# A change to a kernel

A Trainium2 kernel in raw Bass. Each change is traced through the code before it is run; then its result is given, and at the end why.

## The inputs

From the reference program:

~~~python
D_MODEL = 2048
BATCH = 1
SEQ = 256
DEPTH = 1
DEC_BATCH = 8
DEC_SEQ = 1
PAST_LEN = 2048
PAGE_SIZE = 128
A_GROUPS = 8
A_GROUP_DIM = D_MODEL // 16
A_WIDTH = A_GROUPS * A_GROUP_DIM
CHUNK = 128
B_HEADS = 8
B_HEAD_K = 128
B_HEAD_V = D_MODEL // 16
B_KW = B_HEADS * B_HEAD_K
B_VW = B_HEADS * B_HEAD_V
HGRN_CHUNK = 64
N_EXPERTS = 16
N_EXPERT_GROUPS = 4
EXPERTS_PER_GROUP = N_EXPERTS // N_EXPERT_GROUPS
TOP_K = 2
D_FF = D_MODEL // 2
ALPHA = (2.0 * DEPTH) ** 0.25
BETA = (8.0 * DEPTH) ** -0.25
LN_EPS = 1e-5
IN_COLS = 2 * A_WIDTH + 2 * B_KW + 2 * B_VW + 2 * D_MODEL
kernel_name = "hybrid_sgu_hgrn2_grouped_moe_deepnorm_step"
_drawn_inputs = setup_inputs
def setup_inputs(seed: int = 0) -> dict:
    key = jax.random.key(seed)
    ks = jax.random.split(key, 24)
    f32 = jnp.float32
    def nrm(k, shape, scale):
        return scale * jax.random.normal(k, shape, f32)
    return {
        "x_prompt": nrm(ks[0], (BATCH, SEQ, D_MODEL), 1.0),
        "x_sample": nrm(ks[1], (DEC_BATCH, DEC_SEQ, D_MODEL), 1.0),
        "state_hgrn": nrm(ks[2], (DEPTH, DEC_BATCH, B_HEADS, B_HEAD_K, B_HEAD_V), 0.5),
        "w_in": nrm(ks[3], (DEPTH, D_MODEL, IN_COLS), D_MODEL ** -0.5),
        "sgu_ln_g": 1.0 + nrm(ks[4], (DEPTH, A_WIDTH), 0.02),
        "sgu_ln_b": nrm(ks[5], (DEPTH, A_WIDTH), 0.02),
        "w_s": nrm(ks[6], (DEPTH, A_GROUPS, CHUNK, CHUNK), CHUNK ** -0.5),
        "b_s": 1.0 + nrm(ks[7], (DEPTH, A_GROUPS, CHUNK), 0.1),
        "lb_logits": nrm(ks[8], (DEPTH, B_KW), 0.5),
        "hgrn_norm_g": 1.0 + nrm(ks[9], (DEPTH, B_VW), 0.02),
        "w_out_a": nrm(ks[10], (DEPTH, A_WIDTH, D_MODEL), BETA * A_WIDTH ** -0.5),
        "w_out_b": nrm(ks[11], (DEPTH, B_VW, D_MODEL), BETA * B_VW ** -0.5),
        "w_o": nrm(ks[12], (DEPTH, D_MODEL, D_MODEL), BETA * D_MODEL ** -0.5),
        "ln1_g": 1.0 + nrm(ks[13], (DEPTH, D_MODEL), 0.02),
        "ln1_b": nrm(ks[14], (DEPTH, D_MODEL), 0.02),
        "router_w": nrm(ks[15], (D_MODEL, N_EXPERTS), D_MODEL ** -0.5),
        "router_b": nrm(ks[16], (N_EXPERTS,), 0.01),
        "w_gate": nrm(ks[17], (DEPTH, N_EXPERTS, D_MODEL, D_FF), D_MODEL ** -0.5),
        "w_up": nrm(ks[18], (DEPTH, N_EXPERTS, D_MODEL, D_FF), D_MODEL ** -0.5),
        "w_down": nrm(ks[19], (DEPTH, N_EXPERTS, D_FF, D_MODEL), BETA * D_FF ** -0.5),
        "ln2_g": 1.0 + nrm(ks[20], (DEPTH, D_MODEL), 0.02),
        "ln2_b": nrm(ks[21], (DEPTH, D_MODEL), 0.02),
    }
def setup_inputs(seed=0):
    import zlib
    import numpy as np
    out = dict(_drawn_inputs(seed))
    spreads = {}
    factors = {'sgu_ln_g': 22.142,
     'sgu_ln_b': 21.312,
     'hgrn_norm_g': 23.339,
     'ln2_g': 23.55,
     'ln2_b': 22.71,
     'router_b': 2.805,
     'b_s': 4.107}
    for name, (base, spread) in spreads.items():
        noise = np.random.default_rng([zlib.crc32(name.encode()), seed]).standard_normal(out[name].shape)
        drawn = base * np.exp(spread * noise) if base else spread * noise
        out[name] = __import__('jax').numpy.asarray(drawn.astype(out[name].dtype))
    for name, factor in factors.items():
        out[name] = (out[name] * factor).astype(out[name].dtype)
    return out
~~~

## The kernel

This version passes the check below. Parts that the changes do not touch are left out, as marked.

~~~python
from contextlib import ExitStack
import numpy as np
import concourse.bass as bass
from concourse import mybir
F32 = mybir.dt.float32
F32R = mybir.dt.float32r
I32 = mybir.dt.int32
ALU = mybir.AluOpType
ACT = mybir.ActivationFunctionType
AX = mybir.AxisListType
P = 128
D = 2048
NP_ = 256
NS = 8
T = NP_ + NS
KD = D // P
H = 8
# ... lines 18 to 33 left out
N_IN = 80
N_OUT = 32
Q_OUT = N_OUT // 2
QUANTA = N_IN + Q_OUT + KD
QW = KD * P
UNITS = 24
W_FREE = 0
ONCE = 10
UNIT_ORDER = [(0, p, q) for p in (0, 1) for q in range(4)] + [(1, 0, 0)] + [(0, 2, q) for q in range(4)] + [(1, p, q) for p in range(3) for q in range(4) if (p, q) != (0, 0)]
LEVELS = 8
N_SC = 9
WARM_UP = 15
CUTS = (0, 2, 4, 6, 8, 10, 13, 16)
CHUNKS = len(CUTS) - 1
KEEP_WARM = 20
FIRST = 3
BLK = 32
NEAR = 6
def start_of(name):
# ... lines 53 to 61 left out
def build(nc, x_t, w_in, ws_t, w00, b_s, lng, lnb, lbl, normg, state, woa, wob, wo, ln1g, ln1b, rw, rb,
          wg, wu, wd, ln2g, ln2b, y, st_p, st_s, v_s):
    with ExitStack() as ctx:
        def sem(name):
            return ctx.enter_context(nc.semaphore(name))
# ... lines 67 to 97 left out
        def hi_of(q):
            if FIRST <= q < FIRST + 2:
                return w_early[q - FIRST][:, :]
            return w_hi[q % 3 if q < N_IN + Q_OUT else q % 2]
        raw_early = reg_uv[:, 2 * HT:2 * HT + QW]
        lo_early = parts("lo_early", [P, QW], uv_b + 4 * 2 * HT)
        first_raw = low_words[:, 0:FIRST * QW].rearrange("p (k n) -> p k n", k=KD)
        lo_first = parts("lo_first", [P, FIRST * QW], low_b)[:, :].rearrange("p (k n) -> p k n", k=KD)
        def raw_of(q):
            return raw_early if q == FIRST + 1 else raw_w[q % 4]
        def lo_of(q):
            return lo_early[:, :] if q == FIRST + 1 else w_lo[q % 4][:, :]
        def chunk(buf, c):
# ... lines 111 to 118 stand in the diff
        x_hi = parts("x_hi", [P, KD, T], xt_b)
        y_parts = parts("y_parts", [P, 2, 2, H, T], high_b)
        m_hi = parts("m_hi", [P, KD, T], pk_b)
        m_lo = parts("m_lo", [P, KD, T], qg_b)
        def fm(region, at, tiles):
            return region[:, at:at + tiles * T].rearrange("p (k t) -> p k t", t=T)
        vi = fm(reg_uv, 0, H)
        z = reg_uv[:, HT:HT + H * NP_].rearrange("p (k t) -> p k t", t=NP_)
# ... lines 127 to 131 left out
        qf = fm(reg_qg, 0, H)
        gf = fm(reg_qg, HT, H)
        raw_x = fm(reg_uv, 0, KD)
        up = high[:, :, :].rearrange("p a b -> p (a b)")
        scum = up[:, 0:2048].rearrange("p (k t) -> p k t", t=NP_)
        sc = up[:, 2048:4096].rearrange("p (h a t) -> p h a t", a=2, t=P)
        scx = up[:, 4096:5120].rearrange("p (h t) -> p h t", t=P)
        itm = up[:, 5120:8192].rearrange("p (a c) -> p a c", c=W)
        vtm = up[:, 8192:11264].rearrange("p (a c) -> p a c", c=W)
        wsm = up[:, 11264:12288].rearrange("p (g t) -> p g t", t=P)
        mask = up[:, 12288:13312].rearrange("p (l t) -> p l t", t=P)
        near_mask = up[:, 13056:13056 + NEAR * BLK].rearrange("p (l t) -> p l t", t=BLK)
        near = up[:, 4096:4096 + 2 * H * BLK].rearrange("p (h a t) -> p h a t", a=2, t=BLK)
# ... lines 145 to 150 stand in the diff
        v_dram = nc.dram_tensor("sample_v", [H, NS, P], F32, kind="Internal").ap()
        x1 = reg_uv[:, 3 * HT - 3 * D:3 * HT].rearrange("p (a c) -> p a c", c=D)
        gain_rows = reg_uv[:, 0:P]
        gain_fm = reg_uv[:, P:P + 2 * KD].rearrange("p (a k) -> p a k", a=2)
        def natural(tt, rows, c):
            return x1[rows, tt, 512 * c:512 * c + 512].rearrange("t (w p) -> t p w", w=4)
# ... lines 157 to 178 left out
        ident, _ = place("ident", [P, P])
        ones, _ = place("ones", [P, P])
        before = reg_qg[:, 2 * D:2 * D + P]
# ... lines 182 to 184 left out
        def take(n):
            a = at[0]
            at[0] += n
            return small[:, a:a + n]
        eps = take(1)
        lbw = take(4 * H).rearrange("p (a h) -> p a h", h=H)
        omlb = take(H)
        ngain = take(H)
        w00b = take(H)
        stat = take(90).rearrange("p (a n s) -> p a n s", a=3, s=6)
        mv = take(3 * 4).rearrange("p (a s) -> p a s", s=4)
        nm = take(3)
        spare = take(3)
        iota_far = take(CAP)
        iota_i = take(CAP).bitcast(I32)
        order = take(EG * EG).rearrange("p (e f) -> p e f", f=EG)
        ecol = take(E)
        b64 = take(4)
        valid = take(3)
        fqk = take(3 * H * NS).rearrange("p (a h b) -> p a h b", a=3, b=NS)
# ... lines 205 to 215 stand in the diff
        def rtake(n):
            a = rat[0]
            rat[0] += n
            return rt[:, a:a + n]
        def t3(n=E):
            return rtake(3 * n).rearrange("p (a e) -> p a e", a=3)
        rw_fm, rwb = (up[:, 15360 + KD * E * a:15360 + KD * E * (a + 1)].rearrange("p (k e) -> p k e", e=E) for a in range(2))
        ln1_fm = up[:, 15360 + 2 * KD * E:15360 + 2 * KD * E + 2 * KD].rearrange("p (a k) -> p a k", a=2)
        rwg = pick[:, 0:2, :, :].rearrange("p a b s -> p (a b s)").rearrange("p (k e) -> p k e", e=E)
        wsum, bsum, rbw = (low_end[:, E * a:E * (a + 1)] for a in range(3))
        lg_fm = rtake(T)
# ... lines 227 to 250 left out
        psum = [ctx.enter_context(nc.psum_tensor(f"bank{b}", [P, 512], F32)) for b in range(8)]
        x_in = [sem(f"x_in{q}") for q in range(CHUNKS - 1)]; side_in = sem("side_in"); par_in = sem("par_in"); ws_ready = sem("ws_ready"); ln1_in = sem("ln1_in"); router_in = sem("router_in")
        landed = [sem(f"landed{s}") for s in range(8)]
        w_used = sem("w_used"); once_in = {7: sem("once_in7"), 9: sem("once_in9")}
        x_in.append(once_in[7])
        first_in = [sem(f"first_in{c}") for c in range(CHUNKS - 1)] + [once_in[9]]; first_hi = sem("first_hi"); first_lo = sem("first_lo")
        raw_in = [sem(f"raw_in{s}") for s in range(4)]; hi_ready = sem("hi_ready"); lo_ready = sem("lo_ready")
        xh_ready = sem("xh_ready"); xl_ready = sem("xl_ready"); yh_ready = sem("yh_ready"); yl_ready = sem("yl_ready")
        m_sum = sem("m_sum"); mh_ready = sem("mh_ready"); ml_ready = sem("ml_ready"); x_again_in = sem("x_again_in")
        consts = sem("consts"); warm = sem("warm"); pool_chain = sem("pool_chain")
        gemm = sem("gemm"); act_evac = sem("act_evac"); dve_evac = sem("dve_evac")
        lb_exp = sem("lb_exp"); lb_sub = sem("lb_sub")
        f_ready = sem("f_ready"); logf = sem("logf"); k_ready = sem("k_ready")
        i_tr = sem("i_tr"); i_ev = sem("i_ev"); v_tr = sem("v_tr"); v_ev = sem("v_ev")
# ... lines 265 to 271 stand in the diff
        upper_free = sem("upper_free"); outs = sem("outs"); vs_out = sem("vs_out")
        h_tr = sem("h_tr"); h_ev = sem("h_ev"); l_var = sem("l_var"); l_std = sem("l_std"); l_shift = sem("l_shift"); x1_ready = sem("x1_ready"); res_mm = sem("res_mm"); res_ev = sem("res_ev")
        rw_ready = sem("rw_ready"); sums_mm = sem("sums_mm"); sums_ready = sem("sums_ready"); raw_mm = sem("raw_mm"); raw_ev = sem("raw_ev"); lg_mm = sem("lg_mm"); r_max = sem("r_max"); r_exp = sem("r_exp")
        sel_ready = sem("sel_ready"); rank_mm = sem("rank_mm"); count_mm = sem("count_mm"); plan_ready = sem("plan_ready")
        picked = sem("picked"); g_mm = sem("g_mm"); g_ev = sem("g_ev")
# ... lines 277 to 283 stand in the diff
        LEVEL_AT = [I0 + 4, V0 + 1, V0 + 5, V0 + 10, V0 + 15, V0 + 18, V0 + 21, V0 + 24]
        KFIN_AT, STATE_AT = GA0 + 2, GA0 + 4
        SAMPLE_AT = STATE_AT + 1
        PROD_AT = SAMPLE_AT + 2
        OUT_AT = PROD_AT + 2
        assert PROD_AT + H <= GB0
        SGU_AT = OUT_AT + H - 1
# ... lines 291 to 295 left out
        def _(sp):
            for c in range(CHUNKS):
                col = TILE_COL[0] * P
                sp.dma_start(first_raw[:, CUTS[c]:CUTS[c + 1], :], w_in[P * CUTS[c]:P * CUTS[c + 1], col:col + FIRST * P].rearrange("(k p) n -> p k n", p=P)).then_inc(first_in[c], 16)
# ... lines 300 to 303 left out
            def first_unit(m):
                sp.dma_start(ring_slot(first_slot(m)), weights((0, 1), m)).then_inc(landed[first_slot(m)], 16)
            def once_unit(m):
                sp.dma_start(once[m], weights((0, 1), m)).then_inc(once_in[m], 16)
            for q in range(FIRST, QUANTA):
                if q >= FIRST + 2:
                    sp.wait_ge(gemm, max(FIRST, tiles_done(q - 4)))
                if q < N_IN:
                    col = TILE_COL[q] * P
                    src, kk = w_in[:, col:col + P], KD
                elif q < N_IN + Q_OUT:
                    j = (q - N_IN) // 2
                    src, kk = (woa, wob)[(q - N_IN) % 2][:, 2 * P * j:2 * P * (j + 1)], H
# ... lines 317 to 328 stand in the diff
                if j >= 4 and j % 2 == 0 and j <= 12:
                    sp.wait_ge(gemm, N_IN + N_OUT)
                    first_unit(j // 2 - 2)
            for m in (5, 6, 8):
                sp.wait_ge(gemm, N_IN + N_OUT + KD - {5: 2, 6: 1, 8: 0}[m])
                first_unit(m)
            sp.wait_ge(raw_mm, 1)
            once_unit(7)
            once_unit(9)
            def expert_pair(i, experts, first=False, last=False):
                for m in range(ONCE if first else 0, UNITS):
# ... lines 340 to 343 left out
                    sp.wait_ge(w_used, i * UNITS + (W_FREE + m - back + 1))
                    if last and m >= UNITS - 4:
                        q = m % 4
                        src = wd[experts[1], :, 512 * q:512 * q + 512].rearrange("(k p) n -> p k n", p=P)
                        if m < UNITS - 1:
                            sp.dma_start(by_block(ring_slot(s)), src).then_inc(landed[s], 16)
                        else:
                            sp.dma_start(by_block(ring_slot(s))[:, 0:4, :], src[:, 0:4, :]).then_inc(landed[s], 16)
                            sp.dma_start(by_block(ring_slot(s))[:, 4:8, :], src[:, 4:8, :]).then_inc(half_in, 16)
                    else:
                        sp.dma_start(ring_slot(s), weights(experts, m)).then_inc(landed[s], 16)
# ... lines 355 to 358 left out
            sp.wait_ge(plan_ready, 1)
            pairs = sp.value_load(plan[0:1, 0:1], min_val=0, max_val=NOVP)
            with sp.If(pairs > 0):
                sp.wait_ge(gain_ev, 4)
                sp.wait_ge(xg_ready, 7)
# ... lines 364 to 367 left out
            sp.wait_ge(w_used, pairs * UNITS + ((NPAIR - 1) * UNITS + W_FREE + 19))
            for a, par in enumerate((ln2g, ln2b)):
                for nn in range(4):
                    sp.dma_start(ln2q[32 * nn:32 * nn + 32, a, :], par[512 * nn:512 * nn + 512].partition_broadcast(32)).then_inc(ln2q_in, 16)
            def store(tt, c, made):
                sp.wait_ge(ya_ready if tt else y_ready, made)
                sp.dma_start(y[P * tt:P * tt + P, 512 * c:512 * c + 512], acc[:, tt, 512 * c:512 * c + 512]).then_inc(y_out, 16)
# ... lines 375 to 382 left out
            sp.wait_ge(ys_ready, 1)
            for nn in range(2):
                sp.dma_start(y[2 * P:2 * P + NS, 512 * nn:512 * nn + 512], acc_s[32 * nn:32 * nn + NS, :]).then_inc(y_out, 16)
            sp.wait_ge(y_out, 16 * 12)
        @block.gpsimd
        def _(pool):
            n = [0]
            def link(ins):
                n[0] += 1
                ins.then_inc(pool_chain, 1)
                pool.wait_ge(pool_chain, n[0])
# ... lines 394 to 412 left out
            pool.nop().then_inc(consts, 1)
            pool.wait_ge(xl_ready, CHUNKS)
# ... lines 415 to 427 left out
            pool.nop().then_inc(ws_ready, 1)
# ... lines 429 to 431 left out
            with nc.allow_non_contiguous_dma("sample rows"):
                pool.dma_start(v_dram.rearrange("h b v -> b h v"), itm[0:NS, 2, :].rearrange("b (h v) -> b h v", v=P)).then_inc(v_out, 16)
# ... lines 434 to 439 left out
            def load_state(h):
                pool.dma_start(s0b[h % 4], state[:, h].rearrange("b k v -> k b v")).then_inc(s0_in[h % 4], 16)
            for h in range(H):
# ... lines 443 to 450 left out
                pool.wait_ge(s_new, h + 1)
                if h + 2 < H:
                    load_v(h + 2)
                pool.wait_ge(s_q, h + 1)
                pool.dma_start(st_s[:, h].rearrange("b k v -> k b v"), s0b[a]).then_inc(s_out[a], 16)
                if h == 4:
                    pool.wait_ge(v_ln, 3)
                    pool.dma_start(v_s, vtm[0:NS, 2, :]).then_inc(vs_out, 16)
                if 1 <= h and h + 3 < H:
                    pool.wait_ge(s_out[(h - 1) % 4], 16)
# ... lines 461 to 482 left out
            pool.nop().then_inc(quarter_ready, 1)
            pool.wait_ge(hid_ready, 2 * NPAIR - 1)
            for c in range(4):
                for a, par in enumerate((ln2g, ln2b)):
                    pool.dma_start(ln2_rows[32 * c + a:32 * c + a + 1, :], par[512 * c:512 * c + 512].unsqueeze(0)).then_inc(rows_in, 16)
            pool.wait_ge(outs, 16)
            pool.wait_ge(vs_out, 16)
            for a in range(4):
                pool.wait_ge(s_out[a], 16 * 2)
        @block.tensor
        def _(pe):
            def gemm_tile(n, hi, lo, of_hi, of_lo):
                if n >= 4:
                    p = n - 4
                    if p < N_IN:
                        pe.wait_ge(act_evac, p + 1)
                    else:
# ... lines 500 to 507 stand in the diff
                    pe.matmul(out, hi[k], of_hi[:, k, :], start=(k == 0), stop=False)
                    pe.matmul(out, hi[k], of_lo[:, k, :], start=False, stop=False)
                    mm = pe.matmul(out, lo[k], of_hi[:, k, :], start=False, stop=(k == kk - 1))
                mm.then_inc(gemm, 1)
            def transposes(done, src, batch, evacuated):
                if batch:
                    pe.wait_ge(evacuated, 3)
                for tt in range(2):
                    for j in range(4):
                        mm = pe.transpose(psum[4 + tt][:, P * j:P * (j + 1)], src[:, 4 * batch + j, P * tt:P * tt + P], ident[:, :])
                    mm.then_inc(done, 1)
                for j in range(4):
                    mm = pe.matmul(psum[6][32 * j:32 * j + NS, 0:P], src[:, 4 * batch + j, 2 * P:2 * P + NS], ident[:, :], start=True, stop=True)
                mm.then_inc(done, 1)
            def level(lv):
# ... lines 523 to 552 left out
                for h in range(H):
                    for tt in range(2):
                        for j in range(P // BLK):
                            rows, at_t = slice(BLK * j, BLK * j + BLK), P * tt + BLK * j
                            at_col = BLK * (2 * h + tt)
# ... lines 558 to 569 left out
            def side(n):
# ... lines 571 to 600 left out
                if SAMPLE_AT <= n < SAMPLE_AT + H:
                    h = n - SAMPLE_AT
                    b = psum[4]
                    if h:
                        pe.wait_ge(o_ev, h)
# ... lines 606 to 614 left out
                if n == SGU_AT + 1:
                    pe.wait_ge(v_ln, 3)
                    pe.wait_ge(o_ev, 9)
# ... lines 618 to 620 left out
                if SGU_AT <= n < SGU_AT + 4:
                    for g in (2 * (n - SGU_AT), 2 * (n - SGU_AT) + 1):
# ... lines 623 to 625 left out
                        else:
                            pe.wait_ge(o_ev, 8)
                            pe.wait_ge(s_qe, 8)
# ... lines 629 to 634 left out
                if NORM_AT <= n < NORM_AT + 2:
                    for h in range(4 * (n - NORM_AT), 4 * (n - NORM_AT) + 4):
                        b = psum[4 + h % 4]
                        if h >= 4:
                            pe.wait_ge(n_std, h - 3)
                        else:
                            pe.wait_ge(sgu_ev, 9)
                            pe.wait_ge(o_sq, 1)
                        pe.matmul(b[:, 0:T], ones[:, :], osq[:, h, :], start=True, stop=True).then_inc(n_mm, 1)
            def sample_products(h):
# ... lines 645 to 664 stand in the diff
                pe.matmul(psum[7][:, 0:P], ones[:, :], ones[:, :], start=True, stop=True)
            for c in range(CHUNKS):
                for n in range(FIRST):
                    out = psum[n][:, 0:T]
                    hi, lo = hi_of(n).rearrange("p (k n) -> p k n", k=KD), lo_first[:, :, P * n:P * n + P]
                    if n == 0:
                        pe.wait_ge(xl_ready, c + 1)
                    pe.wait_ge(first_lo, FIRST * c + n + 1)
# ... lines 673 to 676 left out
                    if c == CHUNKS - 1:
# ... lines 678 to 726 left out
            pe.wait_ge(half_stats, 1)
# ... lines 728 to 831 left out
            def scatter_first(i, done):
                if done == 1:
# ... lines 834 to 836 left out
                    for nn in range(4):
# ... lines 838 to 840 left out
                        if nn >= 2:
                            mm.then_inc(early_mm, 1)
                elif 2 <= done < 6:
                    tt, two = divmod(done - 2, 2)
                    pe.wait_ge(early_ev, 2 * (done - 2) + 1)
                    for half in range(2):
                        rows = slice(64 * half, 64 * half + 64)
                        pe.matmul(psum[6 + half][:, :], (pick_t, pick_swap)[half][rows, P * tt:P * tt + P], ob[rows, 512 * two:512 * two + 512], start=True, stop=True).then_inc(early_mm, 1)
# ... lines 849 to 872 left out
            def down_last(i):
                pe.wait_ge(rows_in, 16 * 8)
                pe.wait_ge(pick_ev, i + 1)
                pe.wait_ge(early_ev, 9)
                gain_out().then_inc(gain_mm, 1)
# ... lines 878 to 885 left out
                for c in range(4):
                    if c >= 2:
                        pe.wait_ge(lob_act, c - 1)
                        pe.wait_ge(lob_dve, c - 1)
                    wt = by_block(unit(i, 20 + c))
                    for k in range(8):
                        if c == 3 and k == 4:
                            pe.wait_ge(half_in, 32)
# ... lines 894 to 905 left out
            def scatter_last(i, c):
                if c < 3:
                    pe.wait_ge(lob_act, c + 1)
                    pe.wait_ge(lob_dve, c + 1)
# ... lines 910 to 912 left out
                if c == 0:
                    pe.wait_ge(gain_ev, 4)
# ... lines 915 to 959 left out
            def sample_average(n):
                pe.wait_ge(s_part, n + 1)
                pe.matmul(psum[0][:, n:n + 1], quarter, mv[:, 2, n:n + 1], start=True, stop=True).then_inc(s_avg, 1)
            def norm_bank(tt, c):
                return psum[(0, 1, 2, 4)[c] if tt == 0 else (3, 6, 7, 5)[c]]
            def carried(c, ready):
                pe.wait_ge(xg_ready, ready)
                pe.matmul(norm_bank(1, c)[:, :], ident[:, :], scaled_acc[:, 1, 512 * c:512 * c + 512], start=True, stop=False)
            def shifted(tt, c):
                rows = slice(32 * c, 32 * c + 2)
                pe.matmul(norm_bank(tt, c)[:, :], shift_rows[rows, P * tt:P * tt + P], ln2_rows[rows, :], start=(tt == 0), stop=True).then_inc(rank_two, 1)
            def last_norm(made):
# ... lines 972 to 976 left out
                pe.wait_ge(shift_ready, 1)
# ... lines 978 to 981 left out
                mm.then_inc(shift_mm, 1)
                fill(2)
                pe.wait_ge(shift_ev, 1)
# ... lines 985 to 992 left out
                pe.wait_ge(quarter_ready, 1)
                pe.wait_ge(y_ready, 1)
# ... lines 995 to 1003 left out
            with pe.Else():
# ... lines 1005 to 1008 left out
                gain_out().then_inc(gain_mm, 1)
                last_norm(7)
        @block.scalar
        def _(act):
# ... lines 1013 to 1018 left out
            def hi_part(q):
                if q < QUANTA:
                    if q >= FIRST + 2:
                        ahead = 3 if q < N_IN + Q_OUT + 2 else 2
                        act.wait_ge(gemm, tiles_done(q - ahead))
                    act.wait_ge(raw_in[q % 4], 16 * raw_count(q))
                    act.copy(hi_of(q), raw_of(q)).then_inc(hi_ready, 1)
# ... lines 1026 to 1033 stand in the diff
                act.copy(x_hi[:, part, :], raw_x[:, part, :]).then_inc(xh_ready, 1)
# ... lines 1035 to 1044 stand in the diff
                    act.wait_ge(lvl_mm, 4 * (lv + 1))
                    act.wait_ge(lvl_up, lv)
                else:
                    act.wait_ge(logf, 1)
                    act.wait_ge(zeroed, 1)
                h = 1 << lv
# ... lines 1051 to 1054 left out
            dest = {"q": qf, "i": vi, "v": vi, "u": u, "g": gf, "ga": ga, "gb": gb}
            for n in range(N_IN):
                name, j = evac_of[n]
                act.wait_ge(gemm, n + 1)
                src = psum[n % 4][:, 0:T]
                if name == "f":
                    act.activation(pcum[:, j, :], src, ACT.Sigmoid)
                    act.activation(kf[:, j, :], src, ACT.Sigmoid, scale=-1.0).then_inc(act_evac, 1)
                else:
# ... lines 1064 to 1071 left out
                    if name == "gb" and j == 0:
                        act.wait_ge(s_new, 8)
                        act.wait_ge(s_out[0], 32)
                        act.wait_ge(s_out[1], 32)
                    act.activation(dest[name][:, j, :], src, func[name]).then_inc(act_evac, 1)
                if PROD_AT < n <= PROD_AT + H:
                    h = n - PROD_AT - 1
# ... lines 1079 to 1085 stand in the diff
                    act.wait_ge(consts, 1)
                    act.wait_ge(lb_sub, 1)
                    act.activation(lbw[:, 1, :], lbw[:, 1, :], ACT.Exp).then_inc(lb_exp, 1)
                if name == "q" and j == 3:
                    act.wait_ge(f_ready, 1)
                    act.activation(pcum[:, :, 0:NP_], pcum[:, :, 0:NP_], ACT.Ln).then_inc(logf, 1)
# ... lines 1092 to 1104 left out
                if n == SGU_AT + 2:
                    act.wait_ge(o_ev, 9)
                    act.activation(osq[:, :, :], qf[:, :, :], ACT.Square).then_inc(o_sq, 1)
                if NORM_AT <= n < NORM_AT + 2:
                    for h in range(4 * (n - NORM_AT), 4 * (n - NORM_AT) + 4):
                        act.wait_ge(n_mm, h + 1)
                        act.activation(ostd[:, h, :], psum[4 + h % 4][:, 0:T], ACT.Sqrt, bias=eps, scale=1.0 / P).then_inc(n_std, 1)
                if n == Y_AT:
                    act.wait_ge(upper_free, 1)
                    for br, src in ((0, u), (1, qf)):
                        act.copy(y_parts[:, br, 0, :, :], src).then_inc(yh_ready, 1)
            for r in range(Q_OUT):
                if r + 3 < Q_OUT + 2:
                    hi_part(N_IN + r + 3)
                if r % 2 == 1:
                    act.wait_ge(m_sum, r // 2 + 1)
                    act.copy(m_hi[:, r - 1:r + 1, :], gb[:, r - 1:r + 1, :]).then_inc(mh_ready, 1)
# ... lines 1122 to 1125 left out
            act.copy(lg_fm, psum[7][:, 0:T]).then_inc(raw_ev, 1)
# ... lines 1127 to 1141 left out
            def pair(i, last=False):
                for a in range(2):
# ... lines 1144 to 1149 left out
                    act.copy(hidt.rearrange("p j f s -> p (j f s)"), psum[2 * a][:, :]).then_inc(hid_ev, 1)
                    if a == 0:
# ... lines 1152 to 1154 left out
                        act.copy(pick_t, psum[7][:, 0:2 * P + 32]).then_inc(pick_ev, 1)
                    if last and a:
                        act.wait_ge(gain_mm, 1)
                        for c in range(4):
                            act.copy(ln2_gain[:, 512 * c:512 * c + 512], psum[c if c < 2 else 4 + c][:, :]).then_inc(gain_ev, 1)
                        act.activation(spare[:, 2:3], eps, ACT.Sqrt)
                        for c in range(4):
                            act.wait_ge(w_used, i * UNITS + (W_FREE + 20 + c + 1))
                            act.copy(ob[0:64, 256 * c:256 * c + 256], psum[4 + c % 2][0:64, 0:256]).then_inc(lob_act if c < 3 else ob_act, 1)
                    else:
                        act.wait_ge(w_used, i * UNITS + (W_FREE + (13, 24)[a]))
                        if last:
                            act.copy(ob[:, 0:512], psum[4][:, :]).then_inc(ob_act, 1)
                        else:
                            act.copy(ob[64 * a:64 * a + 64, 0:512], psum[4][0:64, :])
                            act.copy(ob[64 * a:64 * a + 64, 512:1024], psum[4][64:128, :]).then_inc(ob_act, 1)
# ... lines 1171 to 1175 left out
            with act.If(pairs > 0):
                with act.Fori(0, pairs) as j:
                    pair(j + NPAIR)
                act.wait_ge(gain_mm, 2)
                for c in range(4):
                    act.copy(ln2_gain[:, 512 * c:512 * c + 512], psum[c if c < 2 else 4 + c][:, :]).then_inc(gain_ev, 1)
                act.wait_ge(again, 3)
            act.wait_ge(l_var, 3)
            act.activation(mv[:, 0:2, 2], mv[:, 0:2, 1], ACT.Sqrt, bias=eps).then_inc(l_std, 1)
            act.wait_ge(shift_mm, 1)
            act.copy(shift_rows[0:98, :], psum[0][0:98, 0:2 * P]).then_inc(shift_ev, 1)
            def scaled(c, made):
                act.wait_ge(rank_two, made)
                act.activation(acc[:, 1, 512 * c:512 * c + 512], psum[(3, 6, 7, 5)[c]][:, :], ACT.Identity, scale=mv[:, 1, 3:4]).then_inc(ya_ready, 1)
# ... lines 1190 to 1195 left out
            act.wait_ge(ys_ready, 1)
            for nn in range(2, 4):
                act.dma_start(y[2 * P:2 * P + NS, 512 * nn:512 * nn + 512], acc_s[32 * nn:32 * nn + NS, :]).then_inc(y_out, 16)
        @block.vector
        def _(dve):
            chain = [0]
            def link(ins):
                chain[0] += 1
                ins.then_inc(dve_chain, 1)
                dve.wait_ge(dve_chain, chain[0])
            def lo_to(q_end):
                while lo_next[0] <= min(q_end, QUANTA - 1):
                    q = lo_next[0]
# ... lines 1209 to 1215 stand in the diff
                part = slice(CUTS[c], CUTS[c + 1])
                dve.wait_ge(xh_ready, c + 1)
                dve.tensor_tensor(x_lo[:, part, :], raw_x[:, part, :], x_hi[:, part, :].bitcast(F32), ALU.subtract).then_inc(xl_ready, 1)
# ... lines 1219 to 1228 stand in the diff
            dve.tensor_tensor(lbw[:, 1, :], lbw[:, 0, :], lbw[:, 0, :], ALU.subtract).then_inc(lb_sub, 1)
            dve.wait_ge(lb_exp, 1)
# ... lines 1231 to 1239 stand in the diff
            link(dve.tensor_tensor(lbw[:, 3, :], lbw[:, 2, :], lbw[:, 2, :], ALU.subtract))
            link(dve.tensor_scalar(omlb, lbw[:, 3, :], -1.0, 1.0, ALU.mult, ALU.add))
            for h in range(H):
                lo_to(h + 2)
                dve.wait_ge(act_evac, h + 1)
# ... lines 1245 to 1247 left out
            link(dve.tensor_copy(fqk[:, 0, :, :], pcum[:, :, NP_:T]))
            dve.tensor_copy(fqk[:, 2, :, :], kf[:, :, NP_:T]).then_inc(f_ready, 1)
            lo_to(17)
            dve.wait_ge(act_evac, 16)
            dve.tensor_copy(fqk[:, 1, :, :], qf[:, :, NP_:T]).then_inc(k_ready, 1)
            def evac_tm(tr, ev, dst, batch):
                for tt in range(2):
                    dve.wait_ge(tr, 3 * batch + tt + 1)
                    dve.tensor_copy(dst[:, tt, 512 * batch:512 * batch + 512], psum[4 + tt][:, :]).then_inc(ev, 1)
                dve.wait_ge(tr, 3 * batch + 3)
                for j in range(4):
                    at_col = 512 * batch + P * j
# ... lines 1260 to 1322 left out
            for tt in range(3):
# ... lines 1324 to 1330 left out
                link(dve.tensor_scalar(row, row, mv[0:m, tt, 0:1], mv[0:m, tt, 3:4], ALU.subtract, ALU.mult))
# ... lines 1332 to 1335 left out
            lo_to(KFIN_AT + 1)
            dve.wait_ge(lvl_exp, 17)
            dve.tensor_tensor(z, z, kf[:, :, 0:NP_], ALU.mult).then_inc(kf_ev, 1)
            lo_to(KFIN_AT + 2)
            dve.wait_ge(kf_tr, 4)
            for r in range(4):
                dve.tensor_copy(ktm[:, r // 2, 512 * (r % 2):512 * (r % 2) + 512], psum[4 + r][:, :]).then_inc(kf_ev, 1)
            lo_to(STATE_AT + 2)
            dve.wait_ge(st_mm, 1)
# ... lines 1345 to 1350 stand in the diff
                link(dve.tensor_tensor(s0b[a], s0b[a], fqk[:, 0, h, :].unsqueeze(2).broadcast_to([P, NS, P]), ALU.mult))
# ... lines 1352 to 1365 stand in the diff
                lo_to(SGU_AT + g // 2 + 2)
                dve.wait_ge(sgu_mm, g + 1)
                link(dve.tensor_tensor(b, b, bsb[:, g:g + 1, :].broadcast_to([P, 2, P]), ALU.add))
                ug = u[:, g, 0:NP_].rearrange("p (a t) -> p a t", t=P)
                dve.tensor_tensor(ug, ug, b, ALU.mult).then_inc(sgu_ev, 1)
            dve.wait_ge(vs_tr, 1)
            vs = psum[6][:, 0:H * NS].rearrange("p (g b) -> p g b", b=NS)
            link(dve.tensor_tensor(vs, vs, w00b.unsqueeze(2).broadcast_to([P, H, NS]), ALU.mult))
            link(dve.tensor_tensor(vs, vs, bsb[:, :, 0:1].broadcast_to([P, H, NS]), ALU.add))
            dve.tensor_tensor(u[:, :, NP_:T], u[:, :, NP_:T], vs, ALU.mult).then_inc(sgu_ev, 1)
            lo_to(NORM_AT + 1)
            dve.wait_ge(o_sq, 1)
            for h in range(H):
                ins = dve.scalar_tensor_tensor(out=qf[:, h, :], in0=qf[:, h, :], scalar=ngain[:, h:h + 1], in1=gf[:, h, :],
# ... lines 1380 to 1391 left out
            dve.wait_ge(s_out[2], 32)
            dve.wait_ge(s_out[3], 32)
            dve.nop().then_inc(upper_free, 1)
            for br, src in ((0, u), (1, qf)):
                lo_to(Y_AT + 2 + br)
                dve.wait_ge(yh_ready, br + 1)
                dve.tensor_tensor(y_parts[:, br, 1, :, :], src, y_parts[:, br, 0, :, :].bitcast(F32), ALU.subtract).then_inc(yl_ready, 1)
            def merged_lo(r):
                dve.wait_ge(mh_ready, r + 1)
                two = slice(2 * r, 2 * r + 2)
                dve.tensor_tensor(m_lo[:, two, :], gb[:, two, :], m_hi[:, two, :].bitcast(F32), ALU.subtract).then_inc(ml_ready, 1)
            lo_to(N_IN + 2)
            dve.wait_ge(act_evac, N_IN)
            for r in range(Q_OUT):
# ... lines 1406 to 1417 left out
                for f in range(2):
# ... lines 1419 to 1424 left out
                    else:
                        dve.tensor_tensor(gb[:, j, :], gb[:, j, :], psum[n % 4][:, 0:T], ALU.mult).then_inc(dve_evac, 1)
# ... lines 1427 to 1451 left out
            for j in range(KD):
# ... lines 1453 to 1463 left out
                if j == KD - 2:
                    dve.memset(sel_at, -1.0)
                    last_stats(0).then_inc(half_stats, 1)
# ... lines 1467 to 1486 left out
            dve.tensor_tensor(logit, logit, r1[:, :, 0:1].broadcast_to([P, 3, E]), ALU.subtract).then_inc(r_max, 1)
# ... lines 1488 to 1558 left out
            def out_part(i, c):
                dve.wait_ge(w_used, i * UNITS + (W_FREE + 20 + c + 1))
                dve.tensor_copy(ob[64:128, 256 * c:256 * c + 256], psum[4 + c % 2][64:128, 0:256]).then_inc(lob_dve if c < 3 else ob_dve, 1)
# ... lines 1562 to 1564 left out
            def add_first(i):
                dve.wait_ge(early_mm, 2)
# ... lines 1567 to 1569 left out
                ins.then_inc(early_ev, 1)
                for tt in range(2):
                    for nn in range(4):
                        part = acc[:, tt, 512 * nn:512 * nn + 512]
                        dve.wait_ge(early_mm, 2 + 4 * tt + nn + 1)
                        dve.tensor_tensor(part, part, psum[6 + nn % 2][:, :], ALU.add).then_inc(early_ev, 1)
            def add_part(i, c):
                for half in range(2):
                    at_col = 512 * c + 256 * half
# ... lines 1579 to 1584 left out
            def gain_part(tt, c):
                cols = slice(512 * c, 512 * c + 512)
                dve.tensor_tensor(scaled_acc[:, tt, cols], acc[:, tt, cols], ln2_gain[:, cols], ALU.mult).then_inc(xg_ready, 1)
# ... lines 1588 to 1624 left out
            def pair(i, last=False, own=False):
# ... lines 1626 to 1640 left out
                if last:
                    dve.wait_ge(early_ev, N_SC)
                    dve.memset(stat[:, 0, 4, 1:2], 1.0)
                    out_part(i, 0)
                    for c in range(4):
                        add_part(i, c)
                        ins = stats_part(i, 0, c)
                        if c < 3:
                            dve.wait_ge(gain_ev, 4)
# ... lines 1650 to 1697 left out
            def scaled(c, made):
                cols = slice(512 * c, 512 * c + 512)
                dve.wait_ge(rank_two, made)
                dve.scalar_tensor_tensor(out=acc[:, 0, cols], in0=scaled_acc[:, 0, cols], scalar=mv[:, 0, 3:4], in1=psum[(0, 1, 2, 4)[c]][:, :],
                                         op0=ALU.mult, op1=ALU.add).then_inc(y_ready, 1)
            def last_norm(own):
                dve.wait_ge(l_std, 2)
                link(dve.reciprocal(mv[:, 0:2, 3], mv[:, 0:2, 2]))
                dve.scalar_tensor_tensor(out=stat[:, 0, 4, 0:1], in0=mv[:, 0, 0:1], scalar=-1.0, in1=mv[:, 0, 3:4], op0=ALU.mult, op1=ALU.mult).then_inc(shift_ready, 1)
# ... lines 1707 to 1712 left out
                dve.bn_aggr(ms[:, 0:2], stat[:, 2, 0, :]).then_inc(s_part, 1)
                gain_part(0, 3)
                dve.wait_ge(xg_ready, 8 if own else 15)
                scaled(0, 1)
                scaled(1, 6)
                dve.wait_ge(s_part, 1)
                dve.wait_ge(s_avg, 1)
                link(dve.tensor_tensor(ms[:, 2:3], ms[:, 0:1], psum[0][:, 0:1], ALU.subtract))
                link(dve.tensor_tensor(ms[:, 2:3], ms[:, 2:3], ms[:, 2:3], ALU.mult))
                dve.tensor_tensor(ms[:, 1:2], ms[:, 1:2], ms[:, 2:3], ALU.add).then_inc(s_part, 1)
                scaled(2, 7)
                scaled(3, 4)
                dve.wait_ge(s_avg, 2)
# ... lines 1726 to 1729 left out
                dve.wait_ge(ln2q_in, 16 * 8)
                link(dve.scalar_tensor_tensor(out=acc_s, in0=acc_s, scalar=ms[:, 0:1], in1=ln2q[:, 0, :], op0=ALU.subtract, op1=ALU.mult))
                dve.scalar_tensor_tensor(out=acc_s, in0=acc_s, scalar=ms[:, 3:4], in1=ln2q[:, 1, :], op0=ALU.mult, op1=ALU.add).then_inc(ys_ready, 1)
# ... lines 1733 to 1788 left out
~~~

## The check

Each version is built for the chip and then run in the instruction-level simulator with its race detector on. The run must end, and the outputs must be finite and agree with the reference within bounds. A version can fail by a data race, a semaphore race, a deadlock, NaN or inf, wrong values, a read of memory that it has not written, or a refusal by the build. The simulator fills memory that was never written with NaN and refuses most reads of bytes that still belong to an earlier tile.

## Change 1, to the kernel above

~~~diff
--- before.py
+++ after.py
@@ -111,8 +111,6 @@
             return buf.rearrange("p (k n) -> p k n", k=KD)[:, CUTS[c]:CUTS[c + 1], :]
         def chunk_of(buf, q, c):
             return buf[:, CUTS[c]:CUTS[c + 1], P * q:P * q + P]
-        def by_rows(buf):
-            return buf.rearrange("p (k n) -> p k n", k=KD)
         def raw_count(q):
             return q // 4 + (1 if q % 4 >= FIRST else 0)
         x_lo = parts("x_lo", [P, KD, T], low_b + 4 * 3 * SLOT)
@@ -145,6 +143,7 @@
         lngb = reg_uv[:, 2 * HT:2 * HT + 2 * W].rearrange("p (a c) -> p a c", c=W)
         bsb = up[:, 15360:16384].rearrange("p (g t) -> p g t", t=P)
         ktm = reg_uv[:, HT:HT + 2 * W].rearrange("p (a c) -> p a c", c=W)
+        apart = up[:, 12288:12288 + 2 * NS * 32].rearrange("p (a n) -> p a n", a=2)
         s0b = [buf[:, 1024 * a:1024 * (a + 1)].rearrange("p (b v) -> p b v", v=P)
                for buf in (reg_uv[:, HT:HT + 2048], up[:, 0:2048]) for a in range(2)]
         vb = [reg_uv[:, 1024 * a:1024 * (a + 1)].rearrange("p (b v) -> p b v", v=P) for a in range(2)]
@@ -205,11 +204,10 @@
         wt_at = fqk.rearrange("p a h b -> p (a h b)")[:, 0:3 * NITEM].rearrange("p (a i) -> p a i", i=NITEM)
         sel_at = take(3 * NITEM).rearrange("p (a i) -> p a i", i=NITEM)
         plan = take(1 + NOV).bitcast(I32)
-        own = take(2 * NS).rearrange("p (c b) -> p c b", b=NS)
         group_sum = take(E)
         assert at[0] <= 648, at
         pick, _ = place("pick", [P, 3, 2, CAP])
-        outer = pick[:, 0:2, :, :].rearrange("p a b s -> p (a b s)")
+        outer = pick[:, 0, :, :].rearrange("p b s -> p (b s)")
         assert where[0] <= 229368, where
         rt = reg_pk
         rat = [KD * P]
@@ -265,7 +263,7 @@
         lvl_exp = sem("lvl_exp"); lvl_z = sem("lvl_z"); lvl_mm = sem("lvl_mm"); lvl_cp = sem("lvl_cp"); lvl_up = sem("lvl_up")
         kf_tr = sem("kf_tr"); kf_ev = sem("kf_ev"); st_mm = sem("st_mm"); st_ev = sem("st_ev")
         v_out = sem("v_out"); vb_in = [sem(f"vb_in{a}") for a in range(2)]; s0_in = [sem(f"s0_in{a}") for a in range(4)]
-        half_stats = sem("half_stats"); s_new = sem("s_new"); s_q = sem("s_q"); s_qe = sem("s_qe"); s_o = sem("s_o"); s_out = [sem(f"s_out{a}") for a in range(4)]
+        half_stats = sem("half_stats"); s_new = sem("s_new"); s_q = sem("s_q"); s_qe = sem("s_qe"); s_o = sem("s_o"); s_oe = sem("s_oe"); s_out = [sem(f"s_out{a}") for a in range(4)]
         o_mm = sem("o_mm"); o_ev = sem("o_ev"); vs_tr = sem("vs_tr"); sgu_mm = sem("sgu_mm"); sgu_ev = sem("sgu_ev")
         v_ln = sem("v_ln"); v_ln_var = sem("v_ln_var"); v_std = sem("v_std")
         o_sq = sem("o_sq"); n_mm = sem("n_mm"); n_std = sem("n_std")
@@ -277,7 +275,7 @@
         silu = sem("silu"); hid_ready = sem("hid_ready"); hid_tr = sem("hid_tr"); hid_ev = sem("hid_ev")
         ob_act = sem("ob_act"); ob_dve = sem("ob_dve"); weighted = sem("weighted"); pick_tr = sem("pick_tr"); pick_ev = sem("pick_ev")
         sc_mm = sem("sc_mm"); sc_ev = sem("sc_ev")
-        early_mm = sem("early_mm"); early_ev = sem("early_ev"); half_in = x_in[0]; half_raw = sem("half_raw"); rows_in = sem("rows_in"); gain_mm = sem("gain_mm"); gain_ev = sem("gain_ev"); xg_ready = sem("xg_ready"); shift_ready = sem("shift_ready"); shift_mm = sem("shift_mm"); shift_ev = sem("shift_ev"); rank_two = sem("rank_two"); ya_ready = sem("ya_ready"); ln2q_in = sem("ln2q_in"); quarter_ready = sem("quarter_ready"); s_part = sem("s_part"); s_avg = sem("s_avg"); lob_act = sem("lob_act"); lob_dve = sem("lob_dve"); again = sem("again"); y_ready = sem("y_ready"); ys_ready = sem("ys_ready"); y_out = sem("y_out")
+        early_mm = sem("early_mm"); early_ev = sem("early_ev"); half_in = x_in[0]; rows_in = sem("rows_in"); gain_mm = sem("gain_mm"); gain_ev = sem("gain_ev"); xg_ready = sem("xg_ready"); shift_ready = sem("shift_ready"); shift_mm = sem("shift_mm"); shift_ev = sem("shift_ev"); rank_two = sem("rank_two"); ya_ready = sem("ya_ready"); ln2q_in = sem("ln2q_in"); quarter_ready = sem("quarter_ready"); s_part = sem("s_part"); s_avg = sem("s_avg"); lob_act = sem("lob_act"); lob_dve = sem("lob_dve"); again = sem("again"); y_ready = sem("y_ready"); ys_ready = sem("ys_ready"); y_out = sem("y_out")
         zeroed = sem("zeroed"); dve_chain = sem("dve_chain")
         I0, V0, U0, GA0, GB0 = (start_of(s) for s in ("i", "v", "u", "ga", "gb"))
         DIAG_AT, I_TR_AT, V_TR_AT = I0 + 1, (I0 + 5, V0), (V0 + 4, V0 + 8)
@@ -317,12 +315,8 @@
                 else:
                     j = q - N_IN - Q_OUT
                     src, kk = wo[:, P * j:P * (j + 1)], KD
-                dst, src = raw_of(q).rearrange("p (k n) -> p k n", k=kk), src.rearrange("(k p) n -> p k n", p=P)
-                if q == FIRST:
-                    sp.dma_start(dst[:, 0:KD // 2, :], src[:, 0:KD // 2, :]).then_inc(half_raw, 16)
-                    sp.dma_start(dst[:, KD // 2:KD, :], src[:, KD // 2:KD, :]).then_inc(raw_in[q % 4], 16)
-                else:
-                    sp.dma_start(dst, src).then_inc(raw_in[q % 4], 16)
+                sp.dma_start(raw_of(q).rearrange("p (k n) -> p k n", k=kk),
+                             src.rearrange("(k p) n -> p k n", p=P)).then_inc(raw_in[q % 4], 16)
                 if q == N_IN + 8:
                     sp.dma_start(xt[:, :, :], x_t.rearrange("(k p) t -> p k t", p=P)).then_inc(x_again_in, 16)
                 j = q - N_IN - Q_OUT
@@ -500,8 +494,6 @@
                         pe.wait_ge(dve_evac, p - N_IN + 1)
                 kk = len(hi)
                 for k in range(kk):
-                    if n == FIRST and k == KD // 2:
-                        pe.wait_ge(lo_ready, 1)
                     if n == N_IN + N_OUT and k % 2 == 0:
                         pe.wait_ge(ml_ready, k // 2 + 1)
                     out = psum[n % 4][:, 0:T]
@@ -645,20 +637,18 @@
                 pe.wait_ge(s_new, h + 1)
                 if h >= 2:
                     pe.wait_ge(s_qe, h - 1)
-                q_of = fqk.rearrange("p a h b -> p (a h b)")[:, NS * (H + h):NS * (H + h) + 32]
-                for j in range(4):
-                    mm = pe.matmul(psum[5 + 2 * (h % 2)][32 * j:32 * j + 32, 0:2 * P], q_of, s0b[h % 4][:, 2 * j:2 * j + 2, :], start=True, stop=True)
+                for c in range(2):
+                    for j in range(4):
+                        b = 2 * j + c
+                        mm = pe.matmul(psum[5 + 2 * (h % 2)][32 * j:32 * j + 32, 0:P], apart[:, h % 2, 32 * b:32 * b + 32], s0b[h % 4][:, b, :], start=(c == 0), stop=(c == 1))
                 mm.then_inc(s_q, 1)
             def sample_out(h):
                 pe.wait_ge(s_qe, h + 1)
-                for c in range(2):
-                    mm = pe.matmul(psum[6][:, NS * h:NS * h + NS], outer[:, P * c:P * c + P], own[:, c, :], start=(c == 0), stop=(c == 1))
-                mm.then_inc(s_o, 1)
+                if h >= 4:
+                    pe.wait_ge(s_oe, 1)
+                pe.transpose(psum[6][:, P * (h % 4):P * (h % 4) + P], outer, ident[:, :]).then_inc(s_o, 1)
             def split_of(q, kk):
-                if q == FIRST:
-                    pe.wait_ge(first_lo, FIRST * CHUNKS + 1)
-                else:
-                    pe.wait_ge(lo_ready, q + 1 - FIRST)
+                pe.wait_ge(lo_ready, q + 1 - FIRST)
                 return tuple(w.rearrange("p (k n) -> p k n", k=kk) for w in (hi_of(q), lo_of(q)))
             pe.wait_ge(warm, 1)
             for _ in range(WARM_UP):
@@ -1026,8 +1016,6 @@
             for c in range(CHUNKS):
                 part = slice(CUTS[c], CUTS[c + 1])
                 act.dma_start(raw_x[:, part, :], x_t[P * CUTS[c]:P * CUTS[c + 1], :].rearrange("(k p) t -> p k t", p=P)).then_inc(x_in[c], 16)
-            act.wait_ge(warm, 1)
-            act.copy(spare[:, 0:1], ones[:, 0:1])
             for c in range(CHUNKS):
                 part = slice(CUTS[c], CUTS[c + 1])
                 act.wait_ge(x_in[c], 16)
@@ -1035,10 +1023,7 @@
                 act.wait_ge(first_in[c], 16)
                 for q in range(FIRST):
                     act.copy(chunk(hi_of(q), c), chunk_of(first_raw, q, c)).then_inc(first_hi, 1)
-            act.wait_ge(half_raw, 16)
-            act.copy(by_rows(hi_of(FIRST))[:, 0:KD // 2, :], by_rows(raw_of(FIRST))[:, 0:KD // 2, :]).then_inc(first_hi, 1)
-            act.wait_ge(raw_in[FIRST % 4], 16 * raw_count(FIRST))
-            act.copy(by_rows(hi_of(FIRST))[:, KD // 2:KD, :], by_rows(raw_of(FIRST))[:, KD // 2:KD, :]).then_inc(hi_ready, 1)
+            hi_part(FIRST)
             hi_part(FIRST + 1)
             def exps(lv):
                 if lv:
@@ -1079,7 +1064,7 @@
                     act.wait_ge(s_q, h + 1)
                     if h:
                         act.wait_ge(s_o, h)
-                    act.copy(outer, psum[5 + 2 * (h % 2)][:, 0:2 * P]).then_inc(s_qe, 1)
+                    act.copy(outer, psum[5 + 2 * (h % 2)][:, 0:P]).then_inc(s_qe, 1)
                 if n + 3 >= FIRST + 2:
                     hi_part(n + 3)
                 if n == 1:
@@ -1209,7 +1194,7 @@
                     dve.wait_ge(hi_ready, q + 1 - FIRST)
                     dve.tensor_tensor(lo_of(q), raw_of(q), hi_of(q).bitcast(F32), ALU.subtract).then_inc(lo_ready, 1)
                     lo_next[0] += 1
-            lo_next = [FIRST + 1]
+            lo_next = [FIRST]
             dve.memset(ones[:, :], 1.0).then_inc(warm, 1)
             dve.memset(up[:, 0:4096 + 2 * H * BLK], 0.0).then_inc(zeroed, 1)
             for c in range(CHUNKS):
@@ -1219,10 +1204,6 @@
                 for q in range(FIRST):
                     dve.wait_ge(first_hi, FIRST * c + q + 1)
                     dve.tensor_tensor(chunk_of(lo_first, q, c), chunk_of(first_raw, q, c), chunk(hi_of(q), c).bitcast(F32), ALU.subtract).then_inc(first_lo, 1)
-            dve.wait_ge(first_hi, FIRST * CHUNKS + 1)
-            dve.tensor_tensor(by_rows(lo_of(FIRST))[:, 0:KD // 2, :], by_rows(raw_of(FIRST))[:, 0:KD // 2, :], by_rows(hi_of(FIRST))[:, 0:KD // 2, :].bitcast(F32), ALU.subtract).then_inc(first_lo, 1)
-            dve.wait_ge(hi_ready, 1)
-            dve.tensor_tensor(by_rows(lo_of(FIRST))[:, KD // 2:KD, :], by_rows(raw_of(FIRST))[:, KD // 2:KD, :], by_rows(hi_of(FIRST))[:, KD // 2:KD, :].bitcast(F32), ALU.subtract).then_inc(lo_ready, 1)
             lo_to(4)
             dve.wait_ge(par_in, 16 * 3)
             dve.wait_ge(consts, 1)
@@ -1231,9 +1212,6 @@
             for j in range(P // BLK):
                 rows = slice(BLK * j, BLK * j + BLK)
                 dve.tensor_copy(near_mask[rows, :, :], mask[rows, 0:NEAR, rows])
-            link(dve.memset(own, 0.0))
-            for c in range(2):
-                dve.tensor_copy(own[:, c, c:NS:2], ident[:, c:P:34])
             dve.tensor_reduce(group_sum.unsqueeze(2), ident[:, :].rearrange("p (g e) -> p e g", g=4)[:, 0:E, :], AX.X, ALU.add)
             link(dve.reciprocal(lbw[:, 2, :], lbw[:, 1, :]))
             link(dve.tensor_tensor(lbw[:, 2, :], lbw[:, 1, :], lbw[:, 2, :], ALU.mult))
@@ -1345,6 +1323,11 @@
             for r in range(2):
                 ins = dve.tensor_copy(scum[:, 4 * r:4 * r + 4, 0:P], psum[4 + r][:, :].rearrange("p (h v) -> p h v", v=P))
             ins.then_inc(st_ev, 1)
+            def sample_rows(r):
+                dve.wait_ge(s_o, 4 * r + 4)
+                dve.tensor_copy(qf[:, 4 * r:4 * r + 4, NP_:T].rearrange("p h (j c) -> p h j c", c=2),
+                                psum[6][:, :].rearrange("p (h j x) -> p h j x", h=4, j=4)[:, :, :, 0:2]).then_inc(s_oe, 1)
+            link(dve.memset(apart, 0.0))
             for h in range(H):
                 a = h % 4
                 dve.wait_ge(s0_in[a], 16 * (h // 4 + 1))
@@ -1352,14 +1335,20 @@
                 dve.wait_ge(o_mm, h + 1)
                 dve.tensor_copy(qf[:, h, 0:NP_], psum[4][:, 0:NP_]).then_inc(o_ev, 1)
                 lo_to(PROD_AT + h + 1)
+                if h == H - 1:
+                    sample_rows(0)
+                if h >= 2:
+                    dve.wait_ge(s_q, h - 1)
+                dve.tensor_copy(apart[:, h % 2, :].rearrange("p (j x) -> p j x", j=4)[:, :, 0:34:33], fqk[:, 1, h, :].rearrange("p (j c) -> p j c", c=2))
                 dve.wait_ge(vb_in[h % 2], 16 * (h // 2 + 1))
                 for b in range(NS):
                     ins = dve.scalar_tensor_tensor(out=s0b[a][:, b, :], in0=vb[h % 2][:, b, :], scalar=fqk[:, 2, h, b:b + 1], in1=s0b[a][:, b, :],
                                                    op0=ALU.mult, op1=ALU.add)
                 ins.then_inc(s_new, 1)
             lo_to(OUT_AT + H + 1)
-            dve.wait_ge(s_o, 8)
-            dve.tensor_copy(qf[:, :, NP_:T], psum[6][:, 0:H * NS].rearrange("p (h b) -> p h b", b=NS)).then_inc(o_ev, 1)
+            sample_rows(1)
+            dve.wait_ge(s_oe, 2)
+            dve.nop().then_inc(o_ev, 1)
             dve.wait_ge(act_evac, U0 + 8)
             for g in range(H):
                 b = psum[(4, 5, 7)[g % 3]][:, 0:NP_].rearrange("p (a t) -> p a t", t=P)
~~~

### Trace

1. Hunks in order.
 - `by_rows` goes.
 - `apart` is added at `up[:, 12288:12800]`, two slots of 256 words.
 - `own` (16 words) goes, and `outer` shrinks to `pick[:, 0]`.
 - Semaphore `s_oe` arrives and `half_raw` leaves.
 - SP loads tile 3 in one DMA on `raw_in[3]`.
 - `gemm_tile` loses its mid-tile wait for n = 3.
 - `sample_products` becomes eight matmuls per head (banks 5 and 7). `sample_out` becomes a transpose into bank 6. `split_of` is made uniform.
 - ACT loses a `warm` wait with a dummy copy, and the split copies of tile 3. Its `outer` copy narrows.
 - DVE starts `lo_next` at 3 and loses two subtracts and the `own` setup. It gains `sample_rows`, a memset and per-head copies into `apart`, and a nop for `o_ev`.

2. Shapes. `rwg` views `pick[:, 0:2]` as KD*E = 16*16 = 256 words, so 4*CAP = 256 and CAP = 64. `outer` is then [128, 128], which matches `psum[5 + 2 * (h % 2)][:, 0:P]`. `small` loses 16 words, and the semaphore count is unchanged.

3. Tile 3 start-up. `raw_in[3]` receives 16 from the single DMA, and `raw_count(3)` = 0 + 1, so `hi_part(3)` waits for 16. It takes no gemm wait, because 3 < 5. Its copy covers all of `hi_of(3)` and brings `hi_ready` to 1. DVE `lo_to(4)` waits `hi_ready` 1 for q = 3, writes `lo_of(3)` and brings `lo_ready` to 1. `split_of(3)` waits `lo_ready` 1. That one wait now covers both halves, so the removed k = 8 wait has nothing left to protect.

4. Leftover counts. `first_hi` and `first_lo` now end at 3*7 = 21 where they ended at 22. The printed waits reach at most `FIRST * c + q + 1` = 21, and the two waits for 22 are removed together with their increments.

5. ACT's `warm` wait. Did any ACT read depend on it? The removed copy was what read `ones`, into `spare[:, 0:1]`. The next ACT operations wait on `x_in` and `first_in`, and the level exponentials wait on `zeroed` themselves. The printed lines show no reader of `spare[:, 0:1]`.

6. Do the bytes of `apart` belong to something live? `mask` is 12288:13312 and `near_mask` is 13056:13248, so `apart` covers mask levels 0 to 3. `wsm` ends at 12288, `bsb` begins at 15360, and `s0b` in `up` ends at 2048. The printed mask reader is the DVE copy into `near_mask`, at the start. The memset comes after `st_mm` on DVE, past the last level at V0 + 24. The level bodies are left out; a DVE reader there precedes the memset in the queue, with DVE's waits on `kf_tr` and `st_mm` between them.

7. Values in `apart`. For each j the 64-word piece gets offsets 0 and 33 from `[:, :, 0:34:33]`, shape [128, 4, 2], from q[2j] and q[2j+1]. Block b = 2j is columns 64j to 64j+31, with q[2j] in its column 0. Block b = 2j+1 is 64j+32 to 64j+63, with q[2j+1] in its column 1. The rest is zero from the linked memset. Output row 32j therefore holds batch 2j and row 32j+1 holds batch 2j+1, and the sums with the zero columns change nothing.

8. Accumulation flags. With c outside, four groups are open at once in one bank. Each is in its own 32-partition quadrant, and the Trainium skill's PSUM page makes a starting matmul clear only the bank × quadrants it writes. `start` for j = 1 leaves quadrant 0's bits set, so c = 1 adds. All 128 rows of columns 0:128 are written before ACT reads them.

9. Reuse of `apart`. Head 0 uses slot 0, head 1 slot 1. Head 2 waits `s_q` 1, set by the last matmul of head 0; head 7 waits `s_q` 6, set by head 5, which used slot 1. The DVE copy carries no increment, but PE waits `s_new` h+1, attached to a later DVE instruction. The Trainium skill describes the VectorE queue as strict FIFO, so that later completion covers the copy.

10. Bank 6. `sample_out(0..3)` transposes fill columns 0:512 and bring `s_o` to 4. `sample_rows(0)` waits 4, and its read of x = 0:2 in each 32 columns gives [128, 4, 4, 2], the shape of `qf[:, 0:4, 256:264]` split as (j c). Row 32j+c became column 32j+c, so batch 2j+c lands correctly. Heads 4 to 7 wait `s_oe` 1 before overwriting, and `sample_rows(1)` waits 8. No DVE read runs beside a PE write in this bank. The fp32 transpose has fp32 source and destination. Earlier full-bank reading (`ktm` copy) is on DVE before `s_new`, which precedes `s_qe`.

11. `outer` is single-buffered: ACT for head h waits `s_o` h, and PE waits `s_qe` h+1. Both directions are closed.

12. Can `s_oe` deadlock? Write S for SAMPLE_AT, so PROD_AT = S+2 and OUT_AT = S+4. The call lines of `sample_products` and `sample_out` are left out; one head per tile from those starts is assumed. `sample_out(4)` stands at S+8. DVE issues `sample_rows(0)` in head 7, needing `o_mm` 8 (S+7), `lo_to(S+10)` and `s_o` 4 (S+7). `hi_part(S+10)` comes in ACT's trip S+7, which needs tile S+7, `s_q` 5 (S+6) and `s_o` 4. Nothing there needs S+8. Then `s_q` 6 comes from S+7, and `s_new` 8 is needed only at S+9.

13. The tail: `lo_to(S+13)` needs ACT's trip S+10, with `s_q` 8 (S+9) and `s_o` 7 (S+10). `sample_out(7)` is at S+11 = SGU_AT. PE first waits `o_ev` 9 at S+12, after `s_o` 8 exists. The cycle question resolves with one tile of slack.

14. `o_ev` 9 is now on a `nop`. A nop does not mark completion, as the Trainium skill warns. Here `dve.wait_ge(s_oe, 2)` stands before it, and `s_oe` is attached to the copies, so both row copies have landed before ACT squares `qf` or PE reuses bank 6.

15. Weighing: no fault was found. The riskiest access is the transpose of heads 4 to 7 over bank 6, closed by `pe.wait_ge(s_oe, 1)`; the next is `apart` over the mask, which rests on DVE order and partly unseen level code. The forecast is that this version passes.

Verdict before the run: it passes the check (chance of passing: 88 in 100).

### Result

The version passed the check. It also gave the right result on a Trainium2 chip.

## Why change 1 passed

A near version failed with a data race:

~~~text
PsumBankConflict: PSUM bank conflict (core 0): PE WRITE(bank6) and the earlier DVE READ(bank6) both use PSUM bank 6, partitions 0-31, and nothing orders them: the earlier instruction is DVE instruction #276 and engine PE is only synchronized with DVE instructions through #265.
Prior Instruction I-10469 : DVE TensorCopy wait:S[s_o]>=1 out=[dt.float32@reg_qg_55_set+256:[[4224, 128], [1, 8]]] in=[dt.float32@bank6_set:[[512, 128], [34, 4], [1, 2]]]  update:S[s_oe]++1
[cut]
~~~

From that version to this one (the hunks that bear on the fault; one other is left out):

~~~diff
--- before.py
+++ after.py
@@ -646,7 +645,7 @@
             def sample_out(h):
                 pe.wait_ge(s_qe, h + 1)
-                if h >= 3:
-                    pe.wait_ge(s_oe, h - 2)
-                pe.transpose(psum[6][:, P * (h % 3):P * (h % 3) + P], outer, ident[:, :]).then_inc(s_o, 1)
+                if h >= 4:
+                    pe.wait_ge(s_oe, 1)
+                pe.transpose(psum[6][:, P * (h % 4):P * (h % 4) + P], outer, ident[:, :]).then_inc(s_o, 1)
             def split_of(q, kk):
                 pe.wait_ge(lo_ready, q + 1 - FIRST)
@@ -1325,9 +1324,8 @@
                 ins = dve.tensor_copy(scum[:, 4 * r:4 * r + 4, 0:P], psum[4 + r][:, :].rearrange("p (h v) -> p h v", v=P))
             ins.then_inc(st_ev, 1)
-            def sample_rows(h):
-                dve.wait_ge(s_o, h + 1)
-                at_col = P * (h % 3)
-                dve.tensor_copy(qf[:, h, NP_:T].rearrange("p (j c) -> p j c", c=2),
-                                psum[6][:, at_col:at_col + 4 * 34].rearrange("p (j x) -> p j x", x=34)[:, :, 0:2]).then_inc(s_oe, 1)
+            def sample_rows(r):
+                dve.wait_ge(s_o, 4 * r + 4)
+                dve.tensor_copy(qf[:, 4 * r:4 * r + 4, NP_:T].rearrange("p h (j c) -> p h j c", c=2),
+                                psum[6][:, :].rearrange("p (h j x) -> p h j x", h=4, j=4)[:, :, :, 0:2]).then_inc(s_oe, 1)
             link(dve.memset(apart, 0.0))
             for h in range(H):
@@ -1338,7 +1336,9 @@
                 dve.tensor_copy(qf[:, h, 0:NP_], psum[4][:, 0:NP_]).then_inc(o_ev, 1)
                 lo_to(PROD_AT + h + 1)
+                if h == H - 1:
+                    sample_rows(0)
                 if h >= 2:
                     dve.wait_ge(s_q, h - 1)
-                dve.tensor_copy(apart[:, h % 2, 0:33 * NS - 32:33], fqk[:, 1, h, :])
+                dve.tensor_copy(apart[:, h % 2, :].rearrange("p (j x) -> p j x", j=4)[:, :, 0:34:33], fqk[:, 1, h, :].rearrange("p (j c) -> p j c", c=2))
                 dve.wait_ge(vb_in[h % 2], 16 * (h // 2 + 1))
                 for b in range(NS):
@@ -1346,11 +1346,7 @@
                                                    op0=ALU.mult, op1=ALU.add)
                 ins.then_inc(s_new, 1)
-                if h >= LAG:
-                    sample_rows(h - LAG)
-            for h in range(H - LAG, H):
-                lo_to(OUT_AT + h + 1)
-                sample_rows(h)
-            dve.wait_ge(s_oe, H)
             lo_to(OUT_AT + H + 1)
+            sample_rows(1)
+            dve.wait_ge(s_oe, 2)
             dve.nop().then_inc(o_ev, 1)
             dve.wait_ge(act_evac, U0 + 8)
~~~

The easiest place to break was bank 6, which PE writes per head and DVE reads. `sample_rows(0)` waits `4 * r + 4` = 4, so it reads only when transposes 0 to 3 are done. Transposes 4 to 7 then wait `pe.wait_ge(s_oe, 1)`, an increment on that read. The second read waits 8, and the `nop` raising `o_ev` to 9 stands behind `dve.wait_ge(s_oe, 2)`.

The near version read one head at a time. The named TensorCopy has `wait:S[s_o]>=1`, so it is `sample_rows(0)`, called by `sample_rows(h - LAG)`; the value of `LAG` is not printed. Its PE side waited `s_oe` only for `h >= 3`. That wait, `h - 2` = 1, orders `sample_out(3)` behind the read, so the conflicting write is likely `sample_out(1)` or `sample_out(2)`. The message does not name it; it says PE knew DVE only through #265 and the read is #276. Different columns do not help.

The rule is in the message and on the Trainium skill's PSUM page: two engines' accesses to one bank and quadrant need an order, whatever the columns. No chip run of the near version is given; the page says such overlap raises an error and spoils data.

The trace in hindsight. Step 10 decided it: `sample_rows(0)` waits 4, heads 4 to 7 wait `s_oe` 1, so "No DVE read runs beside a PE write in this bank" holds, and the near run fails on just that. Steps 12 and 13 recount correctly (S+7, S+8, S+11, S+12), but their call lines are left out and one head per tile is assumed; the pass shows no deadlock occurs. Step 6 also rests on partly unseen lines (the level code). Step 9 infers that a later DVE completion covers the copy into `apart`, without the page's warning that the drain is no data-visibility fence; the simulator and the chip run showed no trouble there.

To carry over. When several results packed into one PSUM bank are read by another engine while further ones are still being written, check that every write to that bank is ordered against every read of it, not only writes to the same columns.
